# A change to a kernel

A Trainium2 kernel in Tile. Each change is traced through the code before it is run; then its result is given, and at the end why.

## The inputs

From the reference program:

~~~python
D_MODEL = 1024
BATCH = 1
SEQ = 1024
DEPTH = 2
CHUNK = 64
Q_BLOCK = 128
FOX_HEADS = 8
FOX_HEAD_DIM = 64
FOX_WIDTH = FOX_HEADS * FOX_HEAD_DIM
POOL_WINDOWS = (2, 4, 8, 16)
POOL_GROUPS = len(POOL_WINDOWS)
POOL_WIDTH = D_MODEL - FOX_WIDTH
POOL_GROUP_DIM = POOL_WIDTH // POOL_GROUPS
EVEN_IN_WIDTH = 3 * FOX_WIDTH + FOX_HEADS + POOL_WIDTH
LRU_WIDTH = D_MODEL
LRU_HEADS = 4
LRU_HEAD_DIM = LRU_WIDTH // LRU_HEADS
CONV_WIDTH = 4
LRU_C = 8.0
D_FF = -(-8 * D_MODEL // (3 * 256)) * 256
RMS_EPS = 1e-6
DEPTH_2 = 1
MLSTM_HEADS = 4
MLSTM_WIDTH = D_MODEL
MLSTM_HEAD_DIM = MLSTM_WIDTH // MLSTM_HEADS
MLSTM_CHUNK = 128
S5_WIDTH = D_MODEL // 2
S5_GROUP = 16
S5_GROUPS = S5_WIDTH // S5_GROUP
S5_STATE = 64
DT_MIN = 0.001
DT_MAX = 0.1
N_BRANCHES = 2
NORM_EPS = 1e-6
IN_TOTAL = 3 * MLSTM_WIDTH + 2 * MLSTM_HEADS + 2 * S5_WIDTH + N_BRANCHES * D_MODEL
_first_inputs = second_inputs
_narrow_inputs = second_inputs
_drawn_inputs = setup_inputs
def setup_inputs(seed=0):
    out = dict(first_inputs(seed))
    for name, value in second_inputs(seed + 1).items():
        if name != "x":
            out[name + "_2"] = value
    return out
def setup_inputs(seed=0):
    import zlib
    import numpy as np
    out = dict(_drawn_inputs(seed))
    spreads = {}
    factors = {'od_b_a': 22.238, 'od_b_x': 8.0, 'b_i_2': 3.681, 'b_glu_2': 2.885}
    for name, (base, spread) in spreads.items():
        noise = np.random.default_rng([zlib.crc32(name.encode()), seed]).standard_normal(out[name].shape)
        drawn = base * np.exp(spread * noise) if base else spread * noise
        out[name] = __import__('jax').numpy.asarray(drawn.astype(out[name].dtype))
    for name, factor in factors.items():
        out[name] = (out[name] * factor).astype(out[name].dtype)
    return out
~~~

## The kernel

This version passes the check below. Parts that the changes do not touch are left out, as marked.

~~~python
from contextlib import ExitStack
from itertools import chain
import numpy as np
import concourse.bass as bass
import concourse.tile as tile
from concourse import mybir
from concourse._compat import with_exitstack
from concourse.masks import make_identity
F32 = mybir.dt.float32
F32R = mybir.dt.float32r
I32 = mybir.dt.int32
BF16 = mybir.dt.bfloat16
AF = mybir.ActivationFunctionType
ALU = mybir.AluOpType
AX = mybir.AxisListType
PSUM = bass.MemoryType.PSUM
D = 1024
NT = 8
T = 512
NH = 2
FFT = 22
EPS = 1e-6
NEG = -1e30
GATE, UP, DOWN = 0, 22, 0
PI = 3.141592653589793
MAGIC = 12582912.0
def f(ap):
    return ap.bitcast(F32)
class Pair:
    def __init__(self, hi, lo):
        self.t = hi, lo
    def __getitem__(self, key):
        assert key[0] == slice(None)
        t = self.t[key[1]]
        return t[(slice(None),) + key[2:]] if len(key) > 2 else t
class Weights:
    def __init__(self, parts, q=4, k0=0):
        self.parts, self.q, self.k0 = parts, q, k0
    def h(self, k):
        k += self.k0
        return self.parts[k // self.q][:, 0, k % self.q]
    def l(self, k):
        k += self.k0
        return self.parts[k // self.q][:, 1, k % self.q]
    def part(self, k0):
        return Weights(self.parts, self.q, self.k0 + k0)
class Model:
    def __init__(self, ctx, tc, io, slots=27, nt2=18):
        self.tc, self.nc, self.io = tc, tc.nc, io
        nc = self.nc
        P = lambda name, bufs=1, **k: ctx.enter_context(tc.tile_pool(name=name, bufs=bufs, **k))
# ... lines 52 to 57 left out
        self.ident = c.tile([128, 128], F32, name="ident")
        make_identity(nc, self.ident)
        self.ones2 = c.tile([128, 2], F32, name="ones2")
        nc.vector.memset(self.ones2, 1.0)
        self.pv = c.tile([128, io["pv"].shape[1]], F32, name="pvt")
# ... lines 63 to 67 left out
    held, turns = (), 0
    def store(self, dst, t):
        self.held = list(self.held) + [(self.turns + 12, dst, t)]
    def flush(self, upto=1 << 30):
        while self.held and self.held[0][0] <= upto:
            _, dst, t = self.held.pop(0)
            self.nc.sync.dma_start(dst, t)
    def tick(self, n=1):
        self.turns += 1
        self.flush(self.turns)
        for e in list(self.bg):
            e[2] += n * e[1]
            while e[2] >= 1:
                e[2] -= 1
                if next(e[0], self) is self:
                    self.bg.remove(e)
                    break
    spread = 1
    def etick(self, n=1):
        if not self.spread:
            self.tick(n)
    def drain(self, g=None):
        if g is None:
            while self.bg:
                self.tick()
            return
        for _ in g:
            pass
        self.bg = [e for e in self.bg if e[0] is not g]
    def start(self, g, rate=1):
        self.bg = list(self.bg) + [[g, rate, 0]]
        return g
    def setup(self):
        pass
    def col(self, name, k, n=1):
        o = self.io["pvmap"][name] + k
        return self.pv[:, o:o + n]
    def _t(self, shape, dt, tag, bufs, name):
        return self.p.tile(list(shape), dt, tag=tag, bufs=bufs, name=name)
    def t4(self, name, shape=(128, 2, T), dt=F32R):
        return self._t(shape, dt, "t4", self.nslots, name)
    def t2(self, name, shape=(128, T), dt=F32):
        return self._t(shape, dt, "t2", self.nt2, name)
    def pair(self, name):
        return Pair(self.t2(name, dt=F32R), self.t2(name, dt=F32R))
    def small(self, name, shape, dt=F32, bufs=2):
        return self._t(shape, dt, name, bufs, name)
    def ps(self, name, shape=(128, T), dt=F32):
        return self.pp.tile(list(shape), dt, tag="ps", bufs=3, name=name)
    def pa(self, name, shape=(128, T), dt=F32):
        return self.pp.tile(list(shape), dt, tag="pa", bufs=3, name=name)
    def pn(self, name, shape=(128, T), dt=F32):
        return self.pp.tile(list(shape), dt, tag="pn", bufs=2, name=name)
    ahead = 90
    def early(self, n):
        return self.tc.high_priority(offset=n)
    def wraw(self, src):
        nk = src.shape[1]
        with self.early(self.ahead):
            raw = self.p.tile([128, 8, 128], F32, tag="raw", bufs=3, name="raw")[:, :nk]
            self.nc.sync.dma_start(raw, src)
        return raw
    def wsplit(self, raw, first=False):
        nc = self.nc
        nk = raw.shape[1]
        with self.early(self.ahead):
            sp = self.p.tile([128, 2, 4, 128], F32R, tag="wsp", bufs=8, name="wsp")[:, :, :nk]
            if first:
                nc.gpsimd.tensor_scalar(sp[:, 0], raw, 1.0, 0.0, ALU.mult, ALU.add)
            else:
                nc.scalar.activation(sp[:, 0], raw, AF.Copy)
        with self.early(self.ahead):
            nc.vector.tensor_tensor(sp[:, 1], raw, f(sp[:, 0]), ALU.subtract)
        return sp
    def wtile(self, src, first=False):
        raw = self.wraw(src)
        return Weights([self.wsplit(raw[:, k:min(k + 4, src.shape[1])], first) for k in range(0, src.shape[1], 4)])
    def wquad(self, s0, s1, rest=False):
        G = self.nc.gpsimd
# ... lines 147 to 150 left out
        def split(n, raw):
            w[n] = Weights([self.wsplit(raw)], q)
        if not rest:
            split("a11", r0[:, lo])
        with self.early(self.ahead):
            t = self.p.tile([128, 8, 128], F32, tag="wss", bufs=1, name="wss")
# ... lines 157 to 159 left out
        with self.early(self.ahead):
            t4 = self.p.tile([128, 4, 128], F32, tag="ws1", bufs=1, name="ws1")[:, :q]
# ... lines 162 to 172 left out
    def wpair(self, arr, c, ks=slice(None)):
        return [self.wtile(arr[2 * c + i][:, ks]) for i in range(2)]
    def mm3(self, ps, sp, xs, wk0=0, order=None, part=(0, None), bg=0):
        nc = self.nc
        order = order or range(len(xs))
        for i, k in list(enumerate(order))[slice(*part)]:
            h, l = sp.h(wk0 + k), sp.l(wk0 + k)
            nc.tensor.matmul(ps, h, xs[k][:, 0], start=i == 0, stop=False)
            nc.tensor.matmul(ps, h, xs[k][:, 1], start=False, stop=False)
            nc.tensor.matmul(ps, l, xs[k][:, 0], start=False, stop=i == len(xs) - 1)
            if bg and self.spread:
                self.tick(bg / len(xs))
    def split(self, src, name, scale=1.0, dst=None, low=None):
        nc = self.nc
        t = dst if dst is not None else self.t4(name)
        nc.scalar.activation(t[:, 0], src, AF.Copy, scale=scale)
        if isinstance(scale, float) and scale == 1.0:
            (low or nc.vector).tensor_tensor(t[:, 1], src, f(t[:, 0]), ALU.subtract)
        else:
            nc.vector.scalar_tensor_tensor(t[:, 1], src, scale, f(t[:, 0]), ALU.mult, ALU.subtract)
        return t
    def fetch(self, srcs, ahead=3):
        srcs, q = list(srcs), []
        self.flush()
        for i in range(len(srcs)):
            while len(q) < min(i + 1 + ahead, len(srcs)):
                t = self.t2("xt")
                self.nc.sync.dma_start(t, srcs[len(q)])
                q.append(t)
            yield q[i]
    def sumsq_step(self, acc, src):
        nc = self.nc
        q = self.t2("sq")
        nc.scalar.activation(q, src, AF.Square)
        if acc is not None:
            nc.vector.tensor_tensor(q, q, acc, ALU.add)
        return q
    def colsum(self, ss):
        pst = self.pn("sst")
        ss = ss if isinstance(ss, list) else [ss]
        n = len(ss)
        for i, s in enumerate(ss):
            for b in range(4):
                self.nc.tensor.matmul(pst[:, 2 * b:2 * b + 2], s[:, 128 * b:128 * b + 128], self.ones2, start=n == 1 or i + b == 0, stop=n == 1 or i + b == n + 2)
        return pst
    def rstd(self, ss, inv_n, eps=None, pool=False):
        with self.early(-20):
            return self._rstd(ss, inv_n, eps, pool)
# ... lines 221 to 232 left out
        for _ in range(3):
# ... lines 234 to 242 left out
    def bcast(self, r):
        pb = self.pn("rb")
        for b in range(4):
            self.nc.tensor.transpose(pb[:, 128 * b:128 * b + 128], r[:, b:b + 1].to_broadcast([128, 128]), self.ident)
        return pb
    def norm_steps(self, h, gname, gi, out, keep=None):
        nc = self.nc
        pb = self.bcast(self.r[h])
        for k, t in enumerate(self.fetch(self.x[h][:NT])):
            nc.vector.scalar_tensor_tensor(t, t, self.col(gname, gi * NT + k), pb, ALU.mult, ALU.mult)
            if keep:
                self.store(keep[k], t)
            out.append(self.split(t, "xs", low=nc.vector if k % 2 else nc.gpsimd))
            yield
    def stats_steps(self, h):
        ss = None
        for k in range(NT):
            t = self.t2("xt")
            self.nc.sync.dma_start(t, self.x[h][k])
            ss = self.sumsq_step(ss, t)
            yield
        yield
        self.r[h] = self.rstd(ss, 1.0 / D)
        yield
    def first_loads(self, h, wsrc):
        w, ts = [], []
        for k in range(NT + 2):
            if k in (0, 5, 8, 9):
                w.append(self.wtile(wsrc[len(w)], True))
            if k < NT:
                ts.append(self.t2("xf"))
                self.nc.sync.dma_start(ts[k], self.x[h][k])
        return w, ts
    def first_raw(self, ts, gname, gi):
        nc = self.nc
        out, ss = [], None
# ... lines 279 to 293 left out
    def first_norm(self, ts, rb, gname, gi, out):
        nc = self.nc
        for k in range(NT):
            t = ts[k]
            nc.vector.scalar_tensor_tensor(t, t, self.col(gname, gi * NT + k), rb, ALU.mult, ALU.mult)
            out.append(self.split(t, "xs", low=nc.vector if k % 2 else nc.gpsimd))
            yield
    def finish_steps(self, h, m, ss, gname, gi, dst=None, last=False, pool=False):
# ... lines 302 to 306 left out
        yield
        rs = self.rstd(ss, 1.0 / D)
        yield
        pb = self.bcast(rs)
        s2, new, done = None, dst or self.xres[h], []
        def stored(s2):
            k, t = done.pop()
            nc.sync.dma_start(new[k], t)
            return s2 if dst is not None else self.sumsq_step(s2, t)
        for k in range(NT):
            mf = m[k // 2][:, k % 2]
            nc.vector.scalar_tensor_tensor(mf, mf, self.col(gname, gi * NT + k), pb, ALU.mult, ALU.mult)
            if k or not last:
                t = next(xin)
            (nc.gpsimd if (last or pool) and k % 2 == 0 else nc.vector).tensor_tensor(t, t, mf, ALU.add)
            if last:
                nc.sync.dma_start(new[k], t)
            else:
                if k:
                    s2 = stored(s2)
                done.append((k, t))
            yield
        if not last:
            s2 = stored(s2)
        self.x[h] = new
        if dst is None:
            yield
            self.r[h] = self.rstd(s2, 1.0 / D)
    def finish(self, *a, rate=1, **k):
        self.fin = self.start(self.finish_steps(*a, **k), rate)
    def finished(self):
        self.drain(self.fin)
    def proj_begin(self, w, xs, order, g, n=1):
        out = []
        for c in range(n):
            out.append((self.ps("po"), self.wtile(w[c])))
            for i in range(NT - 1):
                self.mm3(*out[c], xs, order=order, part=(i, i + 1))
                if i % n == 0:
                    next(g, None)
        self.drain(g)
        return out
    def proj_out(self, w, xs, order=None, begun=(), last=False):
        nc = self.nc
        m, ss = [], None
        for c in range(8):
            if c % 2 == 0:
                m.append(self.t4("m", dt=F32))
            mt = m[-1][:, c % 2]
            ps, sp = begun[c] if c < len(begun) else (self.ps("po"), self.wtile(w[c]))
            self.mm3(ps, sp, xs, order=order, part=(-1 if c < len(begun) else 0, None), bg=1)
            if last and c == 7:
                ss = [ss, self.sumsq_step(None, ps)]
            nc.scalar.activation(mt, ps, AF.Copy)
            if not (last and c == 7):
                ss = self.sumsq_step(ss, mt)
        return m, ss
    def sum_steps(self, load, q, B):
        nc = self.nc
        have = "b11" in B
        names = ("b11", "b21", "b22", "t1", "t2", "t3", "t4")
        for n in names:
            B.setdefault(n, [])
        for k in range(q):
            a, b = load(k, 0), load(k, 1)
            yield
            c, d = load(q + k, 0), load(q + k, 1)
            yield
            t = self.t2("s1")
            nc.vector.tensor_tensor(t, b, a, ALU.subtract)
            if not have:
                B["b11"].append(self.split(a, "b11"))
            B["t1"].append(self.split(t, "st1"))
            nc.vector.tensor_tensor(b, d, b, ALU.subtract)
            yield
            B["b22"].append(self.split(d, "b22", low=nc.gpsimd))
            nc.vector.tensor_tensor(d, d, t, ALU.subtract)
            B["t2"].append(self.split(d, "st2"))
            yield
            B["t3"].append(self.split(b, "st3"))
            if not have:
                B["b21"].append(self.split(c, "b21"))
            nc.vector.tensor_tensor(c, c, d, ALU.subtract)
            B["t4"].append(self.split(c, "st4", dst=self.pair("st4") if k == q - 1 else None))
            yield
    def prod(self, ps, w, xs, start, bg):
        nc = self.nc
        n = len(xs)
        for k in range(n):
            h, l = w.h(k), w.l(k)
            nc.tensor.matmul(ps, h, xs[k][:, 0], start=start and k == 0, stop=False, skip_group_check=not start)
            nc.tensor.matmul(ps, h, xs[k][:, 1], start=False, stop=False, skip_group_check=not start)
            nc.tensor.matmul(ps, l, xs[k][:, 0], start=False, stop=k == n - 1, skip_group_check=not start)
            self.tick(bg / n)
    def quad(self, w, B, sink, bank, m1=None, bg=0.3):
        nc = self.nc
        Y, Z, X = bank("qy"), bank("qz"), bank("qx")
        rest = m1 is not None
        cp = lambda o, i: nc.scalar.activation(o, i, AF.Copy)
        if not rest:
            self.prod(Y, w["a11"], B["b11"], True, bg)
            m1 = self.t2("qm1")
            cp(m1, Y)
        self.prod(Z, w["s1"], B["t1"], True, bg)
        v5 = self.t2("qv5")
        cp(v5, Z)
        self.prod(Y, w["s2"], B["t2"], rest, bg)
        u2 = self.t2("qu2")
        if rest:
            nc.vector.tensor_tensor(u2, Y, m1, ALU.add)
        else:
            cp(u2, Y)
        self.prod(Z, w["s4"], B["b22"], False, bg)
        sink(0, 1, Z, u2)
        self.prod(Y, w["s3"], B["t3"], False, bg)
        u3 = self.t2("qu3")
        if rest:
            nc.vector.tensor_tensor(u3, Y, m1, ALU.add)
        else:
            cp(u3, Y)
        nc.gpsimd.tensor_tensor(v5, v5, u3, ALU.add)
        sink(1, 1, v5, None)
        if rest:
            self.prod(X, w["a22"], B["t4"], True, bg)
            sink(1, 0, X, u3)
        else:
            self.prod(X, w["a12"], B["b21"], True, bg)
            sink(0, 0, X, m1)
            self.prod(Y, w["a22"], B["t4"], False, bg)
            sink(1, 0, Y, None)
    def norm_keep(self, h, gname, gi, B, keep):
        nc = self.nc
        pb = self.bcast(self.r[h])
        B["b11"], B["b21"] = [], []
        for k, t in enumerate(self.fetch(self.x[h][:NT])):
            nc.vector.scalar_tensor_tensor(t, t, self.col(gname, gi * NT + k), pb, ALU.mult, ALU.mult)
            self.store(keep[k], t)
            B["b11" if k < NT // 2 else "b21"].append(self.split(t, "xs", low=nc.vector if k % 2 else nc.gpsimd))
            yield
    def ffn_sums(self, gname, gi, B, keep):
        nc = self.nc
        pb = self.bcast(self.r[1])
        got = self.fetch([(keep if h == 0 else self.x[h])[k + j] for k in range(NT // 2) for j in (0, NT // 2) for h in range(2)])
        def load(k, h):
            t = next(got)
            if h:
                nc.vector.scalar_tensor_tensor(t, t, self.col(gname, gi * NT + k), pb, ALU.mult, ALU.mult)
            return t
        yield from self.sum_steps(load, NT // 2, B)
    def ffn_first(self, l, j, B, st):
        nc, io = self.nc, self.io
        xs = B["b11"] + B["b21"]
        ps, w = [], []
        for i, a in enumerate((io["wg"], io["wu"])):
            w.append(self.wtile(a[l, j]))
            ps.append(self.ps("pf"))
            self.prod(ps[i], w[i], xs[:4], True, 1)
            m1 = self.t2("m1")
            nc.scalar.activation(m1, ps[i], AF.Copy)
            self.store(self.m1d[j + i], m1)
        for i in range(2):
            self.prod(ps[i], w[i].part(4), xs[4:], False, 1)
            if i == 0:
                th = self.t2("th")
                nc.scalar.activation(th, ps[0], AF.Tanh, scale=0.5)
                nc.vector.scalar_tensor_tensor(th, th, 1.0, ps[0], ALU.add, ALU.mult)
        nc.vector.tensor_tensor(th, th, ps[1], ALU.mult)
        self.store(self.hidd[0][j], th)
    def ffn_quad(self, l, j, B, rest):
        nc, io = self.nc, self.io
        g = {}
        def whole(a, b):
            if b is None:
                return a
            t = self.t2("qt")
            nc.vector.tensor_tensor(t, a, b, ALU.add)
            return t
        def gate(i, h, a, b):
            a = whole(a, b)
            t = g[i, h] = self.t2("th")
            nc.scalar.activation(t, a, AF.Tanh, scale=0.5)
            nc.vector.scalar_tensor_tensor(t, t, 1.0, a, ALU.add, ALU.mult)
        def up(i, h, a, b):
            t = g[i, h]
            nc.vector.tensor_tensor(t, whole(a, b), t, ALU.mult)
            self.store(self.hidd[h][j + i], t)
        for i, (a, sink) in enumerate(((io["wg"], gate), (io["wu"], up))):
            m1 = None
            if rest:
                m1 = self.t2("m1")
                self.flush()
                nc.sync.dma_start(m1, self.m1d[j + i])
            self.quad(self.wquad(a[l, j], a[l, j + 1], rest), B, sink, self.pa if i else self.ps, m1)
    def hid_steps(self, h, out):
        for t in self.fetch(self.hidd[h]):
            out.append(self.split(t, "hid", 0.5))
            yield
    def ffn_down(self, l, h, hid, n0=0):
        nc = self.nc
        m, ss = [], None
        for c in range(8):
            if c % 2 == 0:
                m.append(self.t4("m", dt=F32))
            mt = m[-1][:, c % 2]
            ps = self.ps("pd")
            for k0 in range(0, FFT, 8):
                n = min(8, FFT - k0)
                sp = self.wtile(self.io["wd"][l, c][:, k0:k0 + n])
                for k in range(n):
                    h_, l_, x = sp.h(k), sp.l(k), hid[k0 + k]
                    nc.tensor.matmul(ps, h_, x[:, 0], start=k0 + k == 0, stop=False)
                    nc.tensor.matmul(ps, h_, x[:, 1], start=False, stop=False)
                    nc.tensor.matmul(ps, l_, x[:, 0], start=False, stop=k0 + k == FFT - 1)
                    self.tick(1 / 8)
            nc.scalar.activation(mt, ps, AF.Copy)
            ss = self.sumsq_step(ss, mt)
        return m, ss
    def ffn(self, l, B, keep, pre, hook, beside, F, done=0):
        self.ahead = 90
        n = FFT // 2
        for j in range(n - F + done, n):
            if j == n - F + done + 3:
                self.finished()
                nb = self.start(self.ffn_sums(*pre, B, keep), 5.2 / (F - done - 3))
            self.ffn_first(l, 2 * j, B, None)
        self.drain(nb)
        self.ahead = 150
        hid = [], []
        for j in range(n):
            if j == n - 1:
                nb = self.start(self.hid_steps(0, hid[0]), 3.0)
            self.ffn_quad(l, 2 * j, B, j >= n - F)
        self.flush()
        self.drain(nb)
        self.ahead = 90
        bg = self.start(*beside)
        m, ss = self.ffn_down(l, 0, hid[0])
        hid[0].clear()
        nb = self.start(self.hid_steps(1, hid[1]), 3.0)
        self.drain(nb)
        self.finish(0, m, ss, "ffn_post_g", l)
        nb = self.start(chain(self.after(self.fin), hook()), 1.0)
        m, ss = self.ffn_down(l, 1, hid[1])
        self.drain(nb)
        self.drain(bg)
        self.finish(1, m, ss, "ffn_post_g", l, rate=1 if l else 0.85)
    def after(self, g):
        while any(e[0] is g for e in self.bg):
            yield
    def log1p_exp(self, x, shape):
        nc = self.nc
        e = self.small("lpe", shape)
        nc.vector.scalar_tensor_tensor(e, x, -1.0, x, ALU.mult, ALU.max)
        nc.scalar.activation(e, e, AF.Exp, scale=-1.0)
        z = self.small("lpz", shape)
        nc.vector.tensor_scalar(z, e, 2.0, None, ALU.add)
        nc.vector.reciprocal(z, z)
        nc.vector.tensor_tensor(z, z, e, ALU.mult)
        u = self.small("lpu", shape)
        nc.vector.tensor_tensor(u, z, z, ALU.mult)
        p = self.small("lpp", shape)
        nc.vector.tensor_scalar(p, u, 1.0 / 19, None, ALU.mult)
        for c in (17, 15, 13, 11, 9, 7, 5, 3):
            nc.vector.scalar_tensor_tensor(p, p, 1.0 / c, u, ALU.add, ALU.mult)
        nc.vector.scalar_tensor_tensor(p, p, 1.0, z, ALU.add, ALU.mult)
        nc.vector.tensor_scalar(p, p, 2.0, None, ALU.mult)
        return p
    def setup_l1(self):
        nc, c = self.nc, self.cp
        lam = self.col("od_lam", 0, NT)
        sp = self.log1p_exp(lam, [128, NT])
        neg = self.small("sln", [128, NT])
        nc.vector.tensor_scalar(neg, lam, -1.0, 0.0, ALU.mult, ALU.max)
        self.sp4 = c.tile([128, NT], F32, name="sp4")
        self.nsp4 = c.tile([128, NT], F32, name="nsp4")
        self.hba = c.tile([128, NT], F32, name="hba")
        self.hbx = c.tile([128, NT], F32, name="hbx")
        nc.vector.tensor_tensor(neg, neg, sp, ALU.add)
        nc.vector.tensor_scalar(self.sp4, neg, 4.0, None, ALU.mult)
        nc.vector.tensor_scalar(self.nsp4, neg, -4.0, None, ALU.mult)
        nc.vector.tensor_scalar(self.hba, self.col("od_b_a", 0, NT), 0.5, None, ALU.mult)
        nc.vector.tensor_scalar(self.hbx, self.col("od_b_x", 0, NT), 0.5, None, ALU.mult)
        self.l1_halo = c.tile([128, NT, 3], F32, name="l1h")
        self.l1_carry = c.tile([128, NT], F32, name="l1c")
    def conv4(self, ps, wname, bname, k, halo, first, last, name):
        nc = self.nc
        w = lambda i: self.col(wname, i * NT + k)
        y = self.t2(name)
        nc.scalar.activation(y, ps, AF.Identity, scale=w(3), bias=self.col(bname, k))
        for i in range(3):
            s = 3 - i
            nc.vector.scalar_tensor_tensor(y[:, s:], ps[:, :T - s], w(i), y[:, s:], ALU.mult, ALU.add)
            if not first:
                nc.vector.scalar_tensor_tensor(y[:, :s], halo[:, i:], w(i), y[:, :s], ALU.mult, ALU.add)
        if not last:
            nc.vector.tensor_copy(halo, ps[:, T - 3:])
        return y
    def gelu2(self, ps, name, shape=(128, T)):
        nc = self.nc
        t = self.t2(name, shape)
        nc.scalar.activation(t, ps, AF.Square)
        nc.gpsimd.tensor_scalar(t, t, 0.044715, 1.0, ALU.mult, ALU.add)
        nc.vector.tensor_tensor(t, t, ps, ALU.mult)
        nc.scalar.activation(t, t, AF.Tanh, scale=0.7978845608028654)
        nc.vector.scalar_tensor_tensor(t, t, 1.0, ps, ALU.add, ALU.mult)
        return t
    def odd_conv(self, xs, h, hd, st):
        st["xc"], st["xcs"] = [], []
        for i, sp in enumerate(self.wpair(self.io["od_in"], 4 + hd)):
            k = 2 * hd + i
            ps = self.ps("pxr")
            self.mm3(ps, sp, xs, bg=1)
            y = self.conv4(ps, "od_conv_w", "od_conv_b", k, self.l1_halo[:, k], h == 0, h == NH - 1, "xc")
            st["xc"].append(y)
            st["xcs"].append(self.split(y, "xcs"))
            self.etick()
    def odd_gate(self, xs, hd, st):
        st["gl"] = []
        for sp in self.wpair(self.io["od_in"], hd):
            pg = self.ps("pg")
            self.mm3(pg, sp, xs, bg=1)
            st["gl"].append(self.gelu2(pg, "gl"))
            self.etick()
    def odd_rec(self, h, hd, st, out):
        nc = self.nc
        xc, xcs = st["xc"], st["xcs"]
        wax = self.wpair(self.io["od_ax"], hd)
        e = self.t4("re", dt=F32)
        a, ty = [], []
        for i in range(2):
            k = 2 * hd + i
            pr = self.pa("pr")
            self.mm3(pr, wax[i], xcs, wk0=0, bg=0.5)
            a.append(self.t2("ra"))
            nc.scalar.activation(a[i], pr, AF.Tanh, scale=0.5, bias=self.hba[:, k:k + 1])
            s4, n4 = self.sp4[:, k:k + 1], self.nsp4[:, k:k + 1]
            ty.append(self.t2("rt"))
            nc.scalar.activation(ty[i], a[i], AF.Tanh, scale=s4, bias=s4)
            nc.scalar.activation(a[i], a[i], AF.Exp, scale=n4, bias=n4)
            nc.scalar.activation(e[:, i], a[i], AF.Square)
            nc.vector.scalar_tensor_tensor(e[:, i], e[:, i], 1.0, ty[i], ALU.add, ALU.mult)
            pi = self.pa("pi")
            self.mm3(pi, wax[i], xcs, wk0=2, bg=0.5)
            nc.scalar.activation(ty[i], pi, AF.Tanh, scale=0.5, bias=self.hbx[:, k:k + 1])
            nc.vector.scalar_tensor_tensor(ty[i], ty[i], 1.0, xc[i], ALU.add, ALU.mult)
            self.etick()
        nc.scalar.activation(e, e, AF.Sqrt, scale=0.0625)
        for i in range(2):
            k = 2 * hd + i
            nc.vector.tensor_tensor(ty[i], ty[i], e[:, i], ALU.mult)
            nc.vector.tensor_tensor_scan(a[i], a[i], ty[i], 0.0 if h == 0 else self.l1_carry[:, k:k + 1], ALU.mult, ALU.add)
            if h < NH - 1:
                nc.vector.tensor_copy(self.l1_carry[:, k:k + 1], a[i][:, T - 1:])
            t = st["gl"][i]
            nc.vector.tensor_tensor(t, t, a[i], ALU.mult)
            out.append(self.split(t, "yo", low=nc.gpsimd))
    def setup_l0(self):
        nc, c = self.nc, self.cp
        self.ident_bf = c.tile([128, 128], BF16, name="ident_bf")
        nc.vector.tensor_copy(self.ident_bf, self.ident)
        self.twice = c.tile([16, 8], F32, name="twice")
        nc.vector.tensor_tensor(self.twice, self.ident[:16, 0:8], self.ident[:16, 8:16], ALU.add)
        self.mt = c.tile([128, 512], BF16, name="mask_t")
        nc.vector.memset(self.mt, 0.0)
        ms = self.t2("mask_f", [128, 128])
        nc.vector.memset(ms, 0.0)
        nc.gpsimd.affine_select(ms, ms, pattern=[[-1, 128]], compare_op=ALU.is_ge, fill=NEG, base=0, channel_multiplier=1)
        nc.vector.tensor_copy(self.mt[:, 384:], ms)
        ms = self.t2("mask_f", [128, 128])
        nc.vector.memset(ms, 0.0)
        nc.gpsimd.affine_select(ms, ms, pattern=[[1, 128]], compare_op=ALU.is_ge, fill=NEG, base=0, channel_multiplier=-1)
        self.ms = c.tile([128, 128], BF16, name="mask_s")
        nc.vector.tensor_copy(self.ms, ms)
        self.pcnt = c.tile([128, 4, 16], F32, name="pcnt")
        for g in range(4):
            w = 2 << g
            for t in range(w):
                nc.gpsimd.memset(self.pcnt[:, g, t:t + 1], 1.0 / (t + 1))
        self.phalo = c.tile([128, 4, 16], F32, name="phalo")
        self.sums = c.tile([33, T], F32, name="sums")
        nc.vector.memset(self.sums, 0.0)
        self.f_carry = c.tile([8, 1], F32, name="f_carry")
        self.kvd = [[[self.dp.tile([128, 512 if i == 3 else 1024], F32, name=f"kvd{h}_{g}_{i}") for i in range(4)] for g in range(4)] for h in range(NH - 1)]
        self.xsd = [self.dp.tile([128, NT, 2, T], F32, name=f"xsd{h}") for h in range(NH)]
        self.cd = self.dp.tile([8, 2, NH * T], F32, name="cd")
    def xs_store(self, xs, h):
        for k in range(NT):
            self.nc.sync.dma_start(self.xsd[h][:, k], f(xs[k]))
    def xs_load(self, h):
        out = []
        for k in range(NT):
            t = self.t4("xs")
            self.nc.sync.dma_start(f(t), self.xsd[h][:, k])
            out.append(t)
        return out
    def wcols(self, src, name, nk=8, n=8):
        nc = self.nc
        raw = self.small(name + "r", [128, nk, n])
        nc.sync.dma_start(raw, src)
        sp = self.small(name, [128, nk, 2, n], F32R)
        nc.scalar.activation(sp[:, :, 0], raw, AF.Copy)
        nc.vector.tensor_tensor(sp[:, :, 1], raw, f(sp[:, :, 0]), ALU.subtract)
        return sp
    def log_sigmoid(self, x, shape):
        nc = self.nc
        l = self.log1p_exp(x, shape)
        nc.vector.scalar_tensor_tensor(l, x, 0.0, l, ALU.min, ALU.subtract)
        return l
    def rows8(self, xs, w, bias):
        nc = self.nc
        sp = self.wcols(w, "w8")
        pf = self.pn("pf")
        for k in range(NT):
            h = sp[:, k].rearrange("p l n -> p (l n)")
            nc.tensor.matmul(pf[:16], h, xs[k][:, 0], start=k == 0, stop=False)
            nc.tensor.matmul(pf[:16], h, xs[k][:, 1], start=False, stop=k == NT - 1)
# ... lines 723 to 747 left out
    def attn_proj(self, xs, g, ws=None, rb=None):
        nc, io = self.nc, self.io
        def unit(i, name):
            ps = self.ps(name)
            self.mm3(ps, ws[i] if ws else self.wtile(io["ev_in"][(4, 0, 8)[i] + g]), xs, bg=1)
            if rb is None:
                return ps
            t = self.t2("un")
            nc.vector.tensor_tensor(t, ps, rb, ALU.mult)
            return t
        ps = unit(0, "pk")
        K, Q = [], []
# ... lines 760 to 769 left out
        ps = unit(1, "pq")
# ... lines 771 to 780 left out
        ps = unit(2, "pv")
# ... lines 782 to 788 left out
    def flat(i, t):
        return f(t).rearrange("p a b -> p (a b)" if i < 2 else "p a l d -> p (a l d)" if i == 2 else "p a d -> p (a d)")
    def vtiles(self):
        return [self.t4("v", [128, 8, 2, 64]), self.t2("vlo", [128, 8, 64], F32R)]
    def attn_load(self, g, h):
        KV = []
        for hh in range(h):
            t = [self.t4("kl"), self.t4("kl")] + self.vtiles()
            for i in range(4):
                self.nc.sync.dma_start(self.flat(i, t[i]), self.kvd[hh][g][i])
            KV.append((t[:2], t[2:]))
        return KV
    def attn(self, g, h, qkv, KV, out):
# ... lines 802 to 818 left out
        def top(e, b):
            mx = mxs[e]
            for ch in range(h + 1):
# ... lines 822 to 826 left out
                else:
                    junk = self.small("junk", [128, T], BF16, bufs=1)
                    nc.vector.tensor_tensor_reduce(out=junk[:, :w], in0=pm[:, :w], in1=self.mt[:, T - w:], op0=ALU.add, op1=ALU.max,
                                                   scale=1.0, scalar=NEG, accum_out=mx[:, ch, b:b + 1])
            if b < 3:
# ... lines 832 to 844 left out
        of = self.t2("of")
        for e in range(2):
            po, todo = self.pn("pout"), []
            def weigh(j, t0, P, v, a):
                vh, vl = (t[:, a] for t in v)
                vh = vh.rearrange("p a d -> p (a d)")
                nc.tensor.matmul(po[:, t0:], vh, P[:, 0], start=j == 0, stop=False)
                nc.tensor.matmul(po[:64, t0:], vl, P[:, 0], start=False, stop=False)
                nc.tensor.matmul(po[:, t0:], vh, P[:, 1], start=False, stop=j == n - 1)
            for j in range(n):
# ... lines 855 to 866 left out
                P = self.t4("P")[:, :, :w]
# ... lines 868 to 879 left out
        yield
        pd = self.pn("sd", [128, 4, 2])
        for b in range(4):
            nc.tensor.matmul(pd[:, b], self.sums[:, 128 * b:128 * b + 128], self.ident[:33, 0:33:32], start=True, stop=True)
        den = self.small("aden", [128, 8])
        nc.vector.reciprocal(den, pd.rearrange("p b e -> p (b e)"))
        wide = self.t2("adw", [128, 8, 64])
        nc.vector.tensor_copy(wide, den.unsqueeze(2).to_broadcast([128, 8, 64]))
# ... lines 888 to 895 left out
    def pool_in(self, xs, h, g, w0=None, rb=None):
        nc, io = self.nc, self.io
        w = 2 << g
        ps = self.ps("pu")
        self.mm3(ps, w0 or self.wtile(io["ev_in"][12 + g]), xs, bg=1)
        u = self.t4("u", [128, T + 16], F32)
        if h == 0:
# ... lines 903 to 919 left out
        def done():
            if h == 0:
                nc.vector.tensor_tensor(s[:, 16:16 + w], s[:, 16:16 + w], self.pcnt[:, g, :w], ALU.mult)
                nc.vector.tensor_scalar(s[:, 16 + w:], s[:, 16 + w:], 1.0 / w, None, ALU.mult)
                nc.vector.tensor_tensor(s[:, 16:], s[:, 16:], u[:, 16:], ALU.subtract)
            else:
                nc.vector.scalar_tensor_tensor(s[:, 16:], s[:, 16:], 1.0 / w, u[:, 16:], ALU.mult, ALU.subtract)
            return self.split(s[:, 16:], "pl")
        return done
    def pool_out(self, pls, out):
        nc = self.nc
        pw = self.wtile(self.io["ev_pw"])
        for g in range(4):
            pp = self.pa("pp")
            self.mm3(pp, pw, [pls[g]], wk0=g)
            out[4 + g] = self.split(pp, "pout", self.col("ev_pool_scale", g))
            yield
    TA = 20.0
    def layer0(self, emit, side):
        nc, io = self.nc, self.io
# ... lines 940 to 957 left out
        for h in range(NH):
            y, pls = [None] * NT, [None if h else pl0] + [None] * 3
            for g in range(4):
                if g < 3:
                    self.drain(prev)
                KV = self.attn_load(g, h)
# ... lines 964 to 999 left out
    def setup_b2(self):
        nc, c = self.nc, self.cp
        self.hskip = c.tile([128, NT], F32, name="hskip")
        self.hhg = c.tile([128, NT], F32, name="hhg")
        self.hbglu = c.tile([128, 4], F32, name="hbglu")
        for t, n, w in ((self.hskip, "skip_a_2", 8), (self.hhg, "head_g_2", 8), (self.hbglu, "b_glu_2", 4)):
            nc.vector.tensor_scalar(t, self.col(n, 0, w), 0.5, None, ALU.mult)
        self.c_halo = c.tile([128, NT, 3], F32, name="c_halo")
        self.m_carry = c.tile([4, 1], F32, name="m_carry")
        self.ncol = c.tile([128, 4, 2, 2], F32, name="ncol")
        self.halfpi = c.tile([128, 1], F32, name="halfpi")
# ... lines 1011 to 1023 left out
        self.rho4 = c.tile([128, 16], F32, name="rho4")
    def exp_acc(self, x):
        nc = self.nc
        S = [128, 16]
# ... lines 1028 to 1047 left out
    def cmul(self, o, a, b, tmp, eng=None):
        e = eng or self.nc.vector
        e.tensor_tensor(tmp[0], a[0], b[0], ALU.mult)
        e.tensor_tensor(tmp[1], a[1], b[1], ALU.mult)
        e.tensor_tensor(tmp[0], tmp[0], tmp[1], ALU.subtract)
        e.tensor_tensor(tmp[1], a[0], b[1], ALU.mult)
        e.tensor_tensor(o[1], a[1], b[0], ALU.mult)
        e.tensor_tensor(o[1], o[1], tmp[1], ALU.add)
        e.tensor_copy(o[0], tmp[0])
    def s5_tables(self):
        nc, io = self.nc, self.io
        S = [128, 16]
        V, G = nc.vector, nc.gpsimd
# ... lines 1061 to 1064 left out
        def sm(n):
            i = self.s5n[n] = len(self.s5n)
            return big[i // 32][:, i % 32]
        lr, li, ld = (self.col(n, 0, 16) for n in ("s5_lr", "s5_li", "s5_ld"))
        dt = yield from self.exp_acc(ld)
        t0, t1 = sm("t0"), sm("t1")
        V.tensor_tensor(t0, lr, dt, ALU.mult)
        yield
        mag = yield from self.exp_acc(t0)
        yield
        ang = sm("ang")
        V.tensor_tensor(ang, li, dt, ALU.mult)
        V.tensor_scalar(t0, ang, 1.0 / (2 * PI), MAGIC, ALU.mult, ALU.add)
        V.tensor_scalar(t0, t0, MAGIC, None, ALU.subtract)
# ... lines 1079 to 1100 left out
        E = [(et[:, 2 * k], et[:, 2 * k + 1]) for k in range(8)]
# ... lines 1102 to 1133 left out
        R = self.p.tile([128, 2, 2, 256], F32, tag="wss", bufs=1, name="s5R")
        tp = self.p.tile([128, 2, 2, 128], F32, tag="ws1", bufs=1, name="s5rt")
        for g0 in range(0, 16, 2):
# ... lines 1137 to 1153 left out
            yield
        for t, d in zip(big, self.s5c):
            nc.sync.dma_start(d, t)
    def s5_tables2(self):
        nc, io = self.nc, self.io
        V, G = nc.vector, nc.gpsimd
        big = [self.t2("s5c", [128, 32, 16]) for _ in range(2)]
        for t, d in zip(big, self.s5c):
            nc.sync.dma_start(t, d)
        at = lambda n: big[self.s5n[n] // 32][:, self.s5n[n] % 32]
# ... lines 1164 to 1176 left out
        GT = 4
        bc = lambda t, g0: t[:, g0:g0 + GT].unsqueeze(2).to_broadcast([128, GT, 16])
        for g0 in range(0, 16, GT):
            B = self.t2("s5B", [128, 4, GT, 16])
            nc.sync.dma_start(B, io["s5_bc"][:, :, g0:g0 + GT])
            W = self.t2("s5W", [128, 2, GT, 4, 16])
            X = [self.t2("s5E", [128, GT, 5, 16]) for _ in range(2)]
# ... lines 1184 to 1234 left out
    def s5_in(self, xs, h):
        nc, io = self.nc, self.io
        for c in range(2):
            for i, sp in enumerate(self.wpair(io["w2_in"], 12 + c)):
                ps = self.ps("pub")
                self.mm3(ps, sp, xs, bg=3)
                v = ps.rearrange("p (b j) -> p j b", j=4)
                u = self.t4("ub", [128, 2, 4, 128])
                nc.scalar.activation(u[:, 0], v, AF.Copy)
                nc.vector.tensor_tensor(u[:, 1], v, f(u[:, 0]), ALU.subtract)
                nc.sync.dma_start(self.ubd[2 * c + i][:, :, :, 128 * h:128 * h + 128], f(u))
                self.etick(3)
    def s5_main(self):
        nc = self.nc
        V, G = nc.vector, nc.gpsimd
        for gt in range(16):
            k, q = gt // 4, 32 * (gt % 4)
            UW = self.t4("s5UW", [128, 2, 512])
            U = UW[:, 0].rearrange("p (l b) -> p l b", l=2)
            W = UW[:, 1].rearrange("p (c l m) -> p c l m", c=2, l=2)
            RM = self.t4("s5RM", [128, 2, 2, 256], F32)
# ... lines 1256 to 1287 left out
            OK = self.t4("s5OK", [128, 2, 512])
            O = OK[:, 0].rearrange("p (c l m) -> p c l m", c=2, l=2)
            K = OK[:, 1, :256].rearrange("p (l m) -> p l m", l=2)
# ... lines 1291 to 1308 left out
    def mgates(self, xs, h):
        nc = self.nc
        V = nc.vector
# ... lines 1312 to 1327 left out
        A = self.t2("mA")
        V.tensor_tensor(A[:4], pi[:4], cb[:4], ALU.subtract)
        M = self.t2("mM")
# ... lines 1331 to 1355 left out
        for i, sp in enumerate(self.wpair(self.io["w2_in"], hd)):
# ... lines 1357 to 1370 left out
    def mout(self, xs, hd, st):
        st["o"] = []
        for sp in self.wpair(self.io["w2_in"], 8 + hd):
            ps = self.ps("mpo")
            self.mm3(ps, sp, xs, bg=1)
            th = self.t2("mto")
            self.nc.scalar.activation(th, ps, AF.Tanh, scale=0.5)
            st["o"].append(th)
            self.etick()
    def mz(self, xs, hd, st):
        st["z"] = []
        for sp in self.wpair(self.io["w2_in"], 4 + hd):
            ps = self.ps("mpz")
            self.mm3(ps, sp, xs, bg=1)
            th = self.t2("mtz")
            self.nc.scalar.activation(th, ps, AF.Tanh, scale=0.5)
            self.nc.vector.scalar_tensor_tensor(th, th, 1.0, ps, ALU.add, ALU.mult)
            st["z"].append(th)
            self.etick()
    def mattn(self, h, hd, st):
        nc, io = self.nc, self.io
# ... lines 1392 to 1397 left out
        if h:
# ... lines 1399 to 1401 left out
            C = self.t4("mC", [128, 2, 2, 256])
# ... lines 1403 to 1428 left out
        def turned(src, p, name):
            pt = self.pa(name, [128, 2, 256])
            for b in range(2):
                for i in range(2):
                    s = 256 * p + 128 * b
                    nc.tensor.transpose(pt[:, b, 128 * i:128 * i + 128], src[i][:, s:s + 128], self.ident)
            return pt
# ... lines 1436 to 1482 left out
        if not h:
            C = self.t4("mCw", [128, 2, 2, 256])
# ... lines 1485 to 1501 left out
        hn, ss = [], None
        for d in range(2):
# ... lines 1504 to 1518 left out
            hn.append(t)
            ss = self.sumsq_step(ss, t)
            yield
        pd = self.pn("mpd", [128, 4, 2])
        for b in range(4):
            s = slice(128 * b, 128 * b + 128)
            mm(pd[:, b], acc[:, s], self.ones2, start=True, stop=True)
        w = self.small("mw", [128, 4])
        nc.scalar.activation(w, pd[:, :, 0], AF.Abs)
        V.tensor_tensor(w, w, em[:, :, hd], ALU.max)
        V.tensor_tensor(w, w, w, ALU.mult)
# ... lines 1530 to 1544 left out
        def sink(i, h, a, b):
            if b is not None:
                t = self.t2("qt")
                nc.vector.tensor_tensor(t, a, b, ALU.add)
                a = t
            t = self.t2("lt")
            nc.scalar.activation(t, a, AF.Tanh, scale=0.5)
            if c < 32:
                nc.vector.scalar_tensor_tensor(t, t, 1.0, a, ALU.add, ALU.mult)
            self.store(self.lated[h][c + i], t)
        return sink
    def late_firsts(self, cs, xs):
        nc = self.nc
        ps, w = [], []
        for c in cs:
            w.append(self.wtile(self.io["w2_in"][c]))
            ps.append(self.ps("pl"))
            self.prod(ps[-1], w[-1], xs[:4], True, 1)
            m1 = self.t2("m1")
            nc.scalar.activation(m1, ps[-1], AF.Copy)
            self.store(self.m1l[c], m1)
        for c, p, v in zip(cs, ps, w):
            self.prod(p, v.part(4), xs[4:], False, 1)
            self.late_sink(c)(0, 0, p, None)
    def late_rest(self, c, B):
        m1 = self.t2("m1")
        self.flush()
        self.nc.sync.dma_start(m1, self.m1l[c])
        w = self.io["w2_in"]
        self.quad(self.wquad(w[c], w[c + 1], True), B, self.late_sink(c), self.pa if c % 4 else self.ps, m1)
    def late(self, c, h):
        t = self.t2("lu")
        self.nc.sync.dma_start(t, self.lated[h][c])
        return t
# ... lines 1579 to 1594 left out
    def merge(self, h, prep, yn, ys, oa):
        nc, io = self.nc, self.io
        V = nc.vector
# ... lines 1598 to 1612 left out
        for c in range(4):
            pr = [self.late(32 + 2 * c + i, h) for i in range(2)]
            for t, sp in zip(pr, self.wpair(io["w2_ao"], c)):
                pa = self.ps("pya")
                self.mm3(pa, sp, oa, bg=0.5)
# ... lines 1618 to 1628 left out
    TH = 19.0
    def block2(self, xsA, norm, dst):
        io = self.io
# ... lines 1632 to 1665 left out
        B = {"b11": x0[:4], "b21": x0[4:]}
# ... lines 1667 to 1683 left out
        m, ss = self.proj_out(io["w2_o"], mg)
# ... lines 1685 to 1687 left out
        m, ss = self.proj_out(io["w2_o"], mg, last=True)
# ... lines 1689 to 1691 left out
    def run(self, out):
        io = self.io
# ... lines 1694 to 1696 left out
        B, keep = [{}, {}], [[self.dp.tile([128, T], F32, name=f"keep{l}_{k}") for k in range(NT)] for l in range(2)]
        self.hidd = [[self.dp.tile([128, T], F32, name=f"hidd{h}_{j}") for j in range(FFT)] for h in range(NH)]
        self.kept = [[self.dp.tile([128, T], F32, name=f"kept{h}_{k}") for k in range(NT)] for h in range(NH)]
        self.lated = [{c: self.dp.tile([128, T], F32, name=f"lated{h}_{c}") for c in range(28, 48)} for h in range(NH)]
        self.m1l = {c: self.dp.tile([128, T], F32, name=f"m1l{c}") for c in range(28, 48, 2)}
        self.m1d = [self.dp.tile([128, T], F32, name=f"m1d{j}") for j in range(FFT)]
        def side():
            nb = self.start(self.norm_keep(0, "ffn_pre_g", 0, B[0], keep[0]))
            self.tick(1)
            self.drain(nb)
            self.ffn_first(0, FFT - 18, B[0], None)
        def hook(gname, gi, keep=None):
            def steps():
                xs[0] = []
                yield from self.norm_steps(0, gname, gi, xs[0], keep)
            return steps
# ... lines 1713 to 1742 left out
def tile_model(ctx: ExitStack, tc: tile.TileContext, io, out):
    net = Model(ctx, tc, io)
    net.setup_l0()
    net.run(out)
def _blocks(w, c=128):
    k, n = w.shape
    return np.ascontiguousarray(w.reshape(k // 128, 128, n // c, c).transpose(2, 1, 0, 3))
def _pack(vecs):
    cols, m, o = [], {}, 0
    for name, v in vecs:
        a = np.asarray(v).reshape(-1, 128).T
        cols.append(a); m[name] = o; o += a.shape[1]
    return np.ascontiguousarray(np.concatenate(cols, 1)), m
def _layout(i):
# ... lines 1757 to 1759 left out
    V = [(n, a[n]) for n in ("mix_pre_g", "mix_post_g", "ffn_pre_g", "ffn_post_g", "ev_pool_scale", "od_conv_w", "od_conv_b", "od_b_a", "od_b_x", "od_lam",
# ... lines 1761 to 1765 left out
    cols = {"s5_lr": sl(a["lam_re_2"][0]), "s5_li": sl(a["lam_im_2"][0]), "s5_ld": sl(np.repeat(a["log_dt_2"][0][:, None], 64, 1)),
            "s5_d": np.tile(a["D_skip_2"][0].reshape(16, 32).T, (4, 1))}
# ... lines 1768 to 1770 left out
    st = np.stack
    o["wg"] = st([_blocks(w) for w in a["ffn_w_gate"]]); o["wu"] = st([_blocks(w) for w in a["ffn_w_up"]]); o["wd"] = st([_blocks(w) for w in a["ffn_w_down"]])
    e = a["ev_w_in"][0]
    o["ev_in"] = _blocks(np.concatenate([e[:, :1536], e[:, 1544:]], 1)); o["ev_f"] = _blocks(e[:, 1536:1544], 8)[0]
# ... lines 1775 to 1783 left out
def kernel(**inputs):
# ... lines 1785 to 1789 left out
    arrays, io = {}, {"pvmap": pvmap}
    for name, a in lay.items():
        arrays[f"in_{name}_dram"] = a
        io[name] = nc.dram_tensor(f"in_{name}_dram", a.shape, mybir.dt.from_np(a.dtype), kind="ExternalInput").ap()
    out = nc.dram_tensor("out_0_dram", (D, NH * T), F32, kind="ExternalOutput").ap()
# ... lines 1795 to 1799 left out
~~~

## The check

Each version is built for the chip and then run in the instruction-level simulator with its race detector on. The run must end, and the outputs must be finite and agree with the reference within bounds. A version can fail by a data race, a semaphore race, a deadlock, NaN or inf, wrong values, a read of memory that it has not written, or a refusal by the build. The simulator fills memory that was never written with NaN and refuses most reads of bytes that still belong to an earlier tile. Tile gives a tile its slot at its first write; tiles of one tag take their slots in the order in which the code first writes them, while other ready work may be reordered; a deadlock over slots is found when the kernel is built. The race detector takes semaphore waits and drains, with what follows from them, as order. Queue order serves between TensorE's matmuls and transposes, except in the row-tile case below; on another engine it does not order a compute instruction's write after an earlier compute instruction's read, whatever the distance. It also counts as data races, when nothing orders them, two engines on one PSUM bank and 32-partition quadrant, reads included; two matmuls from different row tiles of one tiling mode into one bank and quadrant; and two Pool instructions in which different Q7 cores both read or both write the same 16 partitions, the cores being counted from each operand's start partition. A wait on an engine's compute instruction covers its earlier compute instructions. Most reads of SBUF or PSUM bytes last written under another tensor's name are refused, padding included.

## Change 1, to the kernel above

~~~diff
--- before.py
+++ after.py
@@ -504,22 +504,23 @@
     def ffn_down(self, l, h, hid, n0=0):
         nc = self.nc
         m, ss = [], None
-        for c in range(8):
-            if c % 2 == 0:
-                m.append(self.t4("m", dt=F32))
-            mt = m[-1][:, c % 2]
-            ps = self.ps("pd")
+        for c in range(0, 8, 2):
+            m.append(self.t4("m", dt=F32))
+            ps = [self.ps("pd") for _ in range(2)]
             for k0 in range(0, FFT, 8):
                 n = min(8, FFT - k0)
-                sp = self.wtile(self.io["wd"][l, c][:, k0:k0 + n])
+                sp = [self.wtile(self.io["wd"][l, c + i][:, k0:k0 + n]) for i in range(2)]
                 for k in range(n):
-                    h_, l_, x = sp.h(k), sp.l(k), hid[k0 + k]
-                    nc.tensor.matmul(ps, h_, x[:, 0], start=k0 + k == 0, stop=False)
-                    nc.tensor.matmul(ps, h_, x[:, 1], start=False, stop=False)
-                    nc.tensor.matmul(ps, l_, x[:, 0], start=False, stop=k0 + k == FFT - 1)
-                    self.tick(1 / 8)
-            nc.scalar.activation(mt, ps, AF.Copy)
-            ss = self.sumsq_step(ss, mt)
+                    x = hid[k0 + k]
+                    for p, w in zip(ps, sp):
+                        h_, l_ = w.h(k), w.l(k)
+                        nc.tensor.matmul(p, h_, x[:, 0], start=k0 + k == 0, stop=False)
+                        nc.tensor.matmul(p, h_, x[:, 1], start=False, stop=False)
+                        nc.tensor.matmul(p, l_, x[:, 0], start=False, stop=k0 + k == FFT - 1)
+                    self.tick(2 / 8)
+            for i in range(2):
+                nc.scalar.activation(m[-1][:, i], ps[i], AF.Copy)
+                ss = self.sumsq_step(ss, m[-1][:, i])
         return m, ss
     def ffn(self, l, B, keep, pre, hook, beside, F, done=0):
         self.ahead = 90
~~~

### Trace

1. The diff has one hunk, in `ffn_down`.
 - The loop over `c` becomes four pairs. The `t4` tile `m` is still one per pair, but two `ps` tiles (tag `ps`, 3 bufs) are live together.
 - Weights: two `wtile` calls per `k0`, so 2 `raw` (3 bufs) and 4 `wsp` (8 bufs).
 - Matmuls interleave the two outputs for each `x = hid[k0 + k]`.
 - `self.tick(2 / 8)` runs once per `k` for two columns.
 - Both evacuations into `m[-1][:, i]` move to the end of the pair.

2. Values and indices. For pair 0, `k0` = 0, 8, 16 and `n` = 8, 8, 6. `sp[i].h(k)` reads `parts[k // 4]`, and the last group has parts of 4 and 2 tiles, so k=5 reads parts[1] index 1, which is inside. Each `p` gets `start` only at k0+k=0 and `stop` only at 21. The last pair is c=6, reading columns 6 and 7. The result is m[c//2][:, c%2], as before, and `ss` sums in the same order.

3. PSUM bits. Do the two open accumulation groups clear each other? The Trainium skill's PSUM page says a first matmul clears the bits of its own 2 KiB bank. A `[128, 512]` fp32 tile is 2048 bytes, exactly one bank, so the two tiles lie in different banks and neither clears the other. The copies out are ordered by tile dependencies.

4. Weight slots. One `k0` group holds 4 `wsp` and 2 `raw`. The next group's four `wsp` fit the other four slots. A `raw` is freed by its own splits, which do not need a matmul unless `wsp` is full, and then only by matmuls of an earlier group. This introduces no cycle by itself.

5. Tick totals. Before: 8·22·(1/8) = 22. Now: 4·22·(1/4) = 22. The generators advance equally overall. The positions of the `m` writes within that advance do change:
 - old `m[0]`, `m[1]`, `m[2]`, `m[3]` are first written after c = 0, 2, 4, 6, at advances 2.75, 8.25, 13.75 and 19.25;
 - new ones after each pair, at 5.5, 11, 16.5 and 22.

6. Do the `t4` slots stand this? `slots=27` is the default, and `Model(ctx, tc, io)` passes nothing else; the line setting `self.nslots` is left out. `hid_steps` makes each `hid` by `self.split(t, "hid", 0.5)`, which takes a `t4`: 22 slots. In `ffn_down(l, 1, hid[1])` all 22 are read by every column, so none is released before the last column or pair.

7. Background work in that second call. `self.finish(0, m, ss, ...)` starts `fin` at rate 1, and then `chain(self.after(self.fin), hook())` starts at rate 1.0. Going by the printed yields of `finish_steps` (its first lines are left out):
 - step 1 reaches the first yield, step 2 makes `rs`, steps 3 to 10 are k = 0 to 7, step 11 stores the last tile and yields, step 12 ends it.
 - `fin` stands before `nb` in `self.bg`, so at advance 12 it is removed first. `after` then sees it gone and `hook()` begins in the same tick.
 - The printed `hook` runs `norm_steps`, whose steps each call `self.split(t, "xs", ...)`: one more `t4` each, kept in `xs[0]` for the next layer. Thus xs0 comes at 12, xs1 at 13, xs2 at 14, xs3 at 15, xs4 at 16.
 The four `m` tiles of half 0 have had their last reads by step 10, so they no longer count.

8. Old order by hand: 22 hid + m0 + m1 = 24; xs0 and xs1 make 26; m2 at 13.75 makes 27. Next, xs2 needs a release. c=5 evacuates into m2, which already owns a slot. c=6 and c=7 occupy two `ps` banks, and c=7 can run with c=6 still unevacuated. Its matmuls at k=0, 1, ... release hid[0], hid[1], ..., so xs2 to xs7 and then m3 get slots. The old arrangement closes.

9. New order by hand: 22 hid + m0 + m1 = 24; xs0, xs1, xs2 make 27. xs3 (advance 15) and xs4 (advance 16) come in code before the first write of m2 (16.5). So xs3 needs a released slot, and m2, behind it in the same tag, needs one too.
 - A release of hid[0] requires its last readers: k=0 of the last pair, for both c=6 and c=7, since `for p, w in zip(ps, sp)` reads `x` for both.
 - The `ps` tag has 3 banks. pd4 and pd5 hold two until `nc.scalar.activation(m[-1][:, i], ps[i], AF.Copy)` copies them into m2. pd6 takes the third. pd7 needs the slot of pd4.
 - pd4 waits for m2, m2 waits for a `t4` slot, the slot waits for the k=0 matmul into pd7, and pd7 waits for pd4.
 This is a closed cycle.

10. Can reordering escape it? Ready work may move, but tiles of a tag are first written in code order, so m2 cannot pass xs3. The kept xs tiles are read in the next layer, after this function. `m0` and `m1` are read by `finish(1, ...)`, started after `ffn_down` returns. No other `t4` user listed there can release a slot, and a `beside` generator could only take more. The margin is two tiles (29 wanted against 27), so one extra hidden yield would still leave xs3 at 16, before 16.5.

11. Lesser places. In the first call, `ffn_down(l, 0, hid[0])`, there are 22 + 4 = 26 slots without the hook, which fits unless `beside` takes `t4` tiles; those lines are left out. `self.turns` rises half as often, so `store` holds `t2` tiles over more steps. `fetch` flushes before reading, so the printed DRAM order stands; the `t2` total cannot be formed.

12. Weighing: arithmetic, PSUM groups and weight buffers hold. The cycle over `t4` and `ps` in the second `ffn_down` is met on every schedule, at build. Its residual doubt is the hidden call sites of `hook` and the first lines of `finish_steps`. The forecast is a slot deadlock.

Verdict before the run: it deadlocks (chance of passing: 7 in 100).

### Result

The version deadlocked.

~~~text
DeadlockException: Deadlock detected!
Tile xs_10708 (needed by I-10709, InstActivation from kernel.py::188) is waiting for a slot of tag 't4' of pool 'work' (bufs=27); all of that tag's slots are held by hid_9706, hid_9711, hid_9716, hid_9721, hid_9726, hid_9731, hid_9736, hid_9741, hid_9746, hid_9751, hid_9756, hid_9761, hid_9766, hid_9771, hid_9776, hid_9781, hid_9786, hid_9791, hid_9796, hid_9799, hid_9802, hid_9805, m_10175, m_9808, xs_10586, xs_10632, xs_10662.
Tile pd_10733 (needed by I-10753, InstMatmult from kernel.py::517) is waiting for a slot of tag 'ps' of pool 'psum' (bufs=3); all of that tag's slots are held by pd_10483, pd_10484, pd_10732.
Tile wsp_10950 (needed by I-10951, InstActivation from kernel.py::138) is waiting for a slot of tag 'wsp' (without tag= or offset=, a tile's tag is its name) of pool 'work' (bufs=8); all of that tag's slots are held by wsp_10744, wsp_10747, wsp_10818, wsp_10821, wsp_10890, wsp_10893, wsp_10942, wsp_10945.
Tile raw_11121 (needed by I-11122, InstDMACopy from kernel.py::128) is waiting for a slot of tag 'raw' (without tag= or offset=, a tile's tag is its name) of pool 'work' (bufs=3); all of that tag's slots are held by raw_10948, raw_11024, raw_11032.
If the tiles on a line above must be live at the same time, raise bufs= for their tag or give some of them another tag.
  line 1796, in kernel: with tile.TileContext(nc) as tc:
~~~

## Trying a fix

Step 9 found this cycle: xs_10708 is its xs3, pd_10733 its pd7, and pd_10483, pd_10484 and pd_10732 its pd4, pd5 and pd6. The repair lets pd7 start before pd4 is evacuated, by allocating each pair's second accumulator under tag `pa`.

~~~diff
--- before.py
+++ after.py
@@ -507,5 +507,5 @@
         for c in range(0, 8, 2):
             m.append(self.t4("m", dt=F32))
-            ps = [self.ps("pd") for _ in range(2)]
+            ps = [self.ps("pd"), self.pa("pd")]
             for k0 in range(0, FFT, 8):
                 n = min(8, FFT - k0)
~~~

With pd4 and pd6 in `ps`, and pd5 and pd7 in `pa`, each tag needs two of its three banks. The last pair can then release one hid per k, which serves xs3, xs4, m2 and the rest. No bank is added to the 3 + 3 + 2. The waiting `wsp` and `raw` tiles follow from the same cycle. The remaining risk is a `beside` generator that holds two `pa` banks or several `t4` slots in left-out lines. Chance of passing: 85 in 100.

The patched version passed the check.

The run confirms that moving each pair's second accumulator to `pa` cures the fault, on no chip as yet; the paired matmuls and ticks stay. It takes up to two of the three `pa` banks, which `ffn_down` did not use before. The forecast's "xs3, xs4, m2" is not the order of the first writes: xs4 comes after m2. Its doubt about `beside` concerned left-out lines, and the pass shows only that no such deadlock arose.

## Why change 1 failed

The rule that decides is the check's: tiles of one tag are first written in code order, so an output tile queues behind every earlier request for its tag, and the accumulators awaiting it keep their banks. Before the change at most one undrained column needed a late `m`, and column 7 still found a bank. The patch restores that freedom with banks of a second tag, and no `t4` slot is added.

On a chip. The build stops while the instructions are being ordered, so no program exists and nothing reaches a chip.

The trace in hindsight. The forecast was right, and by the real cause; step 9 decided it. Recounted, 22 + 2 + 3 = 27, ticks 8·22/8 = 4·22/4 = 22, and writes at 5.5, 11, 16.5 and 22 all agree with the code.

Steps 7 to 9 place the `xs` tiles one advance too early. Only 23 numbers lie between `xs_10708` and `pd_10732`, too few for the 36 matmuls that the code issues from advance 15 to 16.5, so the fourth `xs` came at 16. The fifth `xs`, which step 9 puts before the third `m`, comes after it, and in the old order of step 8 the second `xs` comes after m2. The cycle stands all the same, as step 10 foresaw for one extra hidden yield.

The result settles the doubt over `self.nslots` (bufs=27), the hidden call of `hook`, and that no `beside` tile takes a `t4` slot at that point. The advances 12 to 16 in step 7 rested on lines left out, among them the first lines of `finish_steps`; the numbers in the message fit 13 to 16 for the first four `xs`. The patched version leaves those advances as they were and passes, which bears out the missing bank as a link of the cycle.

To carry over. When a loop over output columns is paired, recompute at which background tick each output tile is first written, and list the slot requests of its tag that now come before it. Then check whether the uncopied PSUM tiles leave a bank for the matmul whose reads would release a slot.
